# Building the constant masks inside the first conditioning block instead of in a block of their own

A Trainium2 kernel in raw Bass, reviewed for correctness before it was run.

## The reference

~~~python
import jax, jax.numpy as jnp
from jax import lax
import numpy as np
D_MODEL = 1024
BATCH = 1
SEQ = 512
DEPTH = 1
DEC_BATCH = 8
DEC_SEQ = 16
PAST_LEN = 512
CHUNK = 64
Q_BLOCK = 128
H_ATT = 8
HEAD_DIM = 64
D_ATT = H_ATT * HEAD_DIM
H_SSD = 8
SSD_HEAD_DIM = 64
D_SSD = H_SSD * SSD_HEAD_DIM
SSD_GROUPS = 2
HEADS_PER_GROUP = H_SSD // SSD_GROUPS
SSD_STATE = 64
CONV_W = 4
CONV_DIM = D_SSD + 2 * SSD_GROUPS * SSD_STATE
D_IN = 3 * D_ATT + D_SSD + CONV_DIM + H_SSD
N_KEYS = 128
N_EXPERTS = N_KEYS * N_KEYS
PEER_HEADS = 8
PEER_TOPK = 16
PEER_QDIM = 128
PEER_HALF = PEER_QDIM // 2
PEER_BLOCK = 256
EPS = 1e-6
kernel_name = "hybrid_stickbreak_ssd_peer_stream_step"
def rmsnorm(x, g):
    xf = x.astype(jnp.float32)
    return (xf * lax.rsqrt(jnp.mean(xf * xf, axis=-1, keepdims=True) + EPS) * g).astype(x.dtype)
def stick_breaking(q, k, v, q_pos, k_pos):
    z = jnp.einsum('bqhd,bkhd->bhqk', q, k).astype(jnp.float32) * (HEAD_DIM ** -0.5)
    valid = k_pos[None, :] < q_pos[:, None]
    log_keep = jnp.where(valid, jax.nn.log_sigmoid(-z), 0.0)
    after = lax.cumsum(log_keep, axis=3, reverse=True) - log_keep
    w = jnp.where(valid, jnp.exp(jax.nn.log_sigmoid(z) + after), 0.0)
    return jnp.einsum('bhqk,bkhd->bqhd', w.astype(v.dtype), v)
def ssd_scan(xs, dt, a, bm, cm, h0, q):
    b, l, g, kk, p = xs.shape
    nc = l // q
    xs = xs.reshape(b, nc, q, g, kk, p)
    dt = dt.reshape(b, nc, q, g, kk)
    bm = bm.reshape(b, nc, q, g, -1)
    cm = cm.reshape(b, nc, q, g, -1)
    cum = jnp.cumsum(dt * a, axis=2)
    causal = jnp.tril(jnp.ones((q, q), bool))
    seg = cum[:, :, :, None] - cum[:, :, None, :]
    decay = jnp.exp(jnp.where(causal[:, :, None, None], seg, -jnp.inf))
    xdt = xs * dt[..., None]
    cb = jnp.einsum('bctgn,bcsgn->bctsg', cm, bm)
    y_diag = jnp.einsum('bctsg,bctsgk,bcsgkp->bctgkp', cb, decay, xdt)
    to_end = jnp.exp(cum[:, :, -1:] - cum)
    chunk_states = jnp.einsum('bcsgn,bcsgk,bcsgkp->bcgkpn', bm, to_end, xdt)
    chunk_decay = jnp.exp(cum[:, :, -1])
    def step(h, inp):
        s, d = inp
        return d[..., None, None] * h + s, h
    h_fin, h_in = lax.scan(step, h0.astype(jnp.float32),
                           (jnp.moveaxis(chunk_states, 1, 0), jnp.moveaxis(chunk_decay, 1, 0)))
    h_in = jnp.moveaxis(h_in, 0, 1)
    y_off = jnp.einsum('bctgn,bcgkpn,bctgk->bctgkp', cm, h_in, jnp.exp(cum))
    return (y_diag + y_off).reshape(b, l, g, kk, p), h_fin
def peer_ffn(h, w_pq, sub_keys, u_tab, v_tab):
    b, l, d = h.shape
    n = b * l
    nb = -(-n // PEER_BLOCK)
    t = jnp.pad(h.reshape(n, d), ((0, nb * PEER_BLOCK - n), (0, 0))).reshape(nb, PEER_BLOCK, d)
    def block(xb):
        qh = (xb @ w_pq).reshape(PEER_BLOCK, PEER_HEADS, 2, PEER_HALF)
        s = jnp.einsum('thcd,ckd->thck', qh, sub_keys).astype(jnp.float32)
        s_top, i_top = lax.top_k(s, PEER_TOPK)
        cand = (s_top[:, :, 0, :, None] + s_top[:, :, 1, None, :]).reshape(PEER_BLOCK, PEER_HEADS, PEER_TOPK * PEER_TOPK)
        best, ci = lax.top_k(cand, PEER_TOPK)
        e = (jnp.take_along_axis(i_top[:, :, 0], ci // PEER_TOPK, axis=-1) * N_KEYS
             + jnp.take_along_axis(i_top[:, :, 1], ci % PEER_TOPK, axis=-1))
        gw = jax.nn.softmax(best, axis=-1).reshape(PEER_BLOCK, PEER_HEADS * PEER_TOPK)
        e = e.reshape(PEER_BLOCK, PEER_HEADS * PEER_TOPK)
        act = jax.nn.gelu(jnp.einsum('tkd,td->tk', u_tab[e], xb).astype(jnp.float32)) * gw
        return jnp.einsum('tk,tkd->td', act.astype(xb.dtype), v_tab[e])
    y = lax.map(block, t).reshape(nb * PEER_BLOCK, d)[:n]
    return y.reshape(b, l, d)
def _layer(x, c, k_past, v_past, ssm0, conv0, w_ada, b_ada, g_pre_mix, g_post_mix, g_pre_ffn,
           g_post_ffn, w_in, conv_w, conv_b, dt_bias, a_log, d_skip, g_attn_norm, g_ssd_norm,
           w_out, w_pq, sub_keys, u_tab, v_tab):
    b, l, _ = x.shape
    mod = jax.nn.silu(c) @ w_ada + b_ada
    sh1, sc1, gt1, sh2, sc2, gt2 = [m[:, None, :] for m in jnp.split(mod, 6, axis=-1)]
    h = rmsnorm(x, g_pre_mix) * (1 + sc1) + sh1
    proj = h @ w_in
    cuts = [D_ATT, 2 * D_ATT, 3 * D_ATT, 3 * D_ATT + D_SSD, 3 * D_ATT + D_SSD + CONV_DIM]
    q, k, v, z, xbc, dt_raw = jnp.split(proj, cuts, axis=-1)
    q = q.reshape(b, l, H_ATT, HEAD_DIM)
    k = k.reshape(b, l, H_ATT, HEAD_DIM)
    v = v.reshape(b, l, H_ATT, HEAD_DIM)
    if k_past is None:
        pos = jnp.arange(l)
        outs = [stick_breaking(q[:, s:s + Q_BLOCK], k[:, :s + Q_BLOCK], v[:, :s + Q_BLOCK],
                               pos[s:s + Q_BLOCK], pos[:s + Q_BLOCK])
                for s in range(0, l, Q_BLOCK)]
        o = jnp.concatenate(outs, axis=1)
    else:
        past = k_past.shape[1]
        k_all = jnp.concatenate([k_past.astype(k.dtype), k], axis=1)
        v_all = jnp.concatenate([v_past.astype(v.dtype), v], axis=1)
        o = stick_breaking(q, k_all, v_all, past + jnp.arange(l), jnp.arange(past + l))
    attn_o = rmsnorm(o.reshape(b, l, D_ATT), g_attn_norm)
    conv_in = jnp.concatenate([conv0.astype(xbc.dtype), xbc], axis=1)
    conv_new = conv_in[:, -(CONV_W - 1):]
    xbc = lax.conv_general_dilated(conv_in, conv_w.astype(conv_in.dtype), (1,), 'VALID',
                                   dimension_numbers=('NWC', 'WIO', 'NWC'),
                                   feature_group_count=CONV_DIM)
    xbc = jax.nn.silu(xbc + conv_b)
    xs, bm, cm = jnp.split(xbc, [D_SSD, D_SSD + SSD_GROUPS * SSD_STATE], axis=-1)
    xs = xs.reshape(b, l, SSD_GROUPS, HEADS_PER_GROUP, SSD_HEAD_DIM)
    bm = bm.reshape(b, l, SSD_GROUPS, SSD_STATE)
    cm = cm.reshape(b, l, SSD_GROUPS, SSD_STATE)
    dt = jax.nn.softplus((dt_raw + dt_bias).astype(jnp.float32)).reshape(b, l, SSD_GROUPS, HEADS_PER_GROUP)
    a = -jnp.exp(a_log.astype(jnp.float32)).reshape(SSD_GROUPS, HEADS_PER_GROUP)
    h0 = ssm0.reshape(b, SSD_GROUPS, HEADS_PER_GROUP, SSD_HEAD_DIM, SSD_STATE)
    chunk = CHUNK if l % CHUNK == 0 else l
    y, h_fin = ssd_scan(xs, dt, a, bm, cm, h0, chunk)
    y = y + d_skip.reshape(SSD_GROUPS, HEADS_PER_GROUP, 1) * xs
    ssd_o = rmsnorm((y.reshape(b, l, D_SSD) * jax.nn.silu(z)).astype(x.dtype), g_ssd_norm)
    mix = jnp.concatenate([attn_o, ssd_o], axis=-1) @ w_out
    x = x + gt1 * rmsnorm(mix, g_post_mix)
    h2 = rmsnorm(x, g_pre_ffn) * (1 + sc2) + sh2
    f = peer_ffn(h2, w_pq, sub_keys, u_tab, v_tab)
    x = x + gt2 * rmsnorm(f, g_post_ffn)
    ssm_new = h_fin.reshape(b, H_SSD, SSD_HEAD_DIM, SSD_STATE).astype(ssm0.dtype)
    return x, k, v, ssm_new, conv_new
def setup_inputs(seed: int = 0) -> dict:
    key = jax.random.key(seed)
    ks = jax.random.split(key, 32)
    f32 = jnp.float32
    def nrm(k, shape, scale):
        return jax.random.normal(k, shape, f32) * scale
    L = DEPTH
    dt0 = jnp.exp(jax.random.uniform(ks[20], (L, H_SSD), f32, np.log(1e-3), np.log(1e-1)))
    return {
        "x_prompt": nrm(ks[0], (BATCH, SEQ, D_MODEL), 1.0),
        "x_sample": nrm(ks[1], (DEC_BATCH, DEC_SEQ, D_MODEL), 1.0),
        "c_prompt": nrm(ks[2], (BATCH, D_MODEL), 1.0),
        "c_sample": nrm(ks[3], (DEC_BATCH, D_MODEL), 1.0),
        "cache_k": nrm(ks[4], (L, DEC_BATCH, PAST_LEN, H_ATT, HEAD_DIM), 1.0),
        "cache_v": nrm(ks[5], (L, DEC_BATCH, PAST_LEN, H_ATT, HEAD_DIM), 1.0),
        "state_ssm": nrm(ks[6], (L, DEC_BATCH, H_SSD, SSD_HEAD_DIM, SSD_STATE), 0.5),
        "state_conv": nrm(ks[7], (L, DEC_BATCH, CONV_W - 1, CONV_DIM), 1.0),
        "w_ada": nrm(ks[8], (L, D_MODEL, 6 * D_MODEL), 0.5 * D_MODEL ** -0.5),
        "b_ada": nrm(ks[9], (L, 6 * D_MODEL), 0.01),
        "g_pre_mix": 1.0 + nrm(ks[10], (L, D_MODEL), 0.05),
        "g_post_mix": 1.0 + nrm(ks[11], (L, D_MODEL), 0.05),
        "g_pre_ffn": 1.0 + nrm(ks[12], (L, D_MODEL), 0.05),
        "g_post_ffn": 1.0 + nrm(ks[13], (L, D_MODEL), 0.05),
        "w_in": nrm(ks[14], (L, D_MODEL, D_IN), D_MODEL ** -0.5),
        "conv_w": nrm(ks[15], (L, CONV_W, 1, CONV_DIM), CONV_W ** -0.5),
        "conv_b": nrm(ks[16], (L, CONV_DIM), 0.01),
        "dt_bias": dt0 + jnp.log(-jnp.expm1(-dt0)),
        "a_log": jnp.log(jax.random.uniform(ks[17], (L, H_SSD), f32, 1.0, 16.0)),
        "d_skip": 1.0 + nrm(ks[18], (L, H_SSD), 0.05),
        "g_attn_norm": 1.0 + nrm(ks[19], (L, D_ATT), 0.05),
        "g_ssd_norm": 1.0 + nrm(ks[21], (L, D_SSD), 0.05),
        "w_out": nrm(ks[22], (L, D_ATT + D_SSD, D_MODEL), (D_ATT + D_SSD) ** -0.5),
        "w_pq": nrm(ks[23], (L, D_MODEL, PEER_HEADS * PEER_QDIM), D_MODEL ** -0.5),
        "sub_keys": nrm(ks[24], (L, 2, N_KEYS, PEER_HALF), PEER_HALF ** -0.5),
        "u_tab": nrm(ks[25], (L, N_EXPERTS, D_MODEL), D_MODEL ** -0.5),
        "v_tab": nrm(ks[26], (L, N_EXPERTS, D_MODEL), D_MODEL ** -0.5),
    }
def reference(x_prompt, x_sample, c_prompt, c_sample, cache_k, cache_v, state_ssm, state_conv,
              w_ada, b_ada, g_pre_mix, g_post_mix, g_pre_ffn, g_post_ffn, w_in, conv_w, conv_b,
              dt_bias, a_log, d_skip, g_attn_norm, g_ssd_norm, w_out, w_pq, sub_keys, u_tab, v_tab):
    bp = x_prompt.shape[0]
    xp, xq = x_prompt, x_sample
    kp, vp, sp, cp, kq, vq, sq, cq = [], [], [], [], [], [], [], []
    for i in range(DEPTH):
        lw = (w_ada[i], b_ada[i], g_pre_mix[i], g_post_mix[i], g_pre_ffn[i], g_post_ffn[i],
              w_in[i], conv_w[i], conv_b[i], dt_bias[i], a_log[i], d_skip[i], g_attn_norm[i],
              g_ssd_norm[i], w_out[i], w_pq[i], sub_keys[i], u_tab[i], v_tab[i])
        ssm_zero = jnp.zeros((bp, H_SSD, SSD_HEAD_DIM, SSD_STATE), xp.dtype)
        conv_zero = jnp.zeros((bp, CONV_W - 1, CONV_DIM), xp.dtype)
        xp, k1, v1, s1, c1 = _layer(xp, c_prompt, None, None, ssm_zero, conv_zero, *lw)
        xq, k2, v2, s2, c2 = _layer(xq, c_sample, cache_k[i], cache_v[i], state_ssm[i], state_conv[i], *lw)
        kp.append(k1); vp.append(v1); sp.append(s1); cp.append(c1)
        kq.append(k2); vq.append(v2); sq.append(s2); cq.append(c2)
    return (xp, xq, jnp.stack(kp), jnp.stack(vp), jnp.stack(sp), jnp.stack(cp),
            jnp.stack(kq), jnp.stack(vq), jnp.stack(sq), jnp.stack(cq))
_drawn_inputs = setup_inputs
def setup_inputs(seed=0):
    import zlib
    import numpy as np
    out = dict(_drawn_inputs(seed))
    spreads = {}
    factors = {'g_post_ffn': 3.926, 'conv_b': 3.235}
    for name, (base, spread) in spreads.items():
        noise = np.random.default_rng([zlib.crc32(name.encode()), seed]).standard_normal(out[name].shape)
        drawn = base * np.exp(spread * noise) if base else spread * noise
        out[name] = __import__('jax').numpy.asarray(drawn.astype(out[name].dtype))
    for name, factor in factors.items():
        out[name] = (out[name] * factor).astype(out[name].dtype)
    return out
~~~

## The kernel before

This version passed the check below.

Parts that the change does not touch are left out, as marked.

~~~python
from contextlib import ExitStack, contextmanager
import numpy as np
import concourse.bass as bass
from concourse import mybir
F32 = mybir.dt.float32
F32R = mybir.dt.float32r
BF16 = mybir.dt.bfloat16
U32 = mybir.dt.uint32
ALU = mybir.AluOpType
ACT = mybir.ActivationFunctionType
AX = mybir.AxisListType.X
ds = bass.ds
P = 128
D = 1024
KD = D // P
SEQ = 512
NSEQ, LSEQ = 8, 16
NT = 5
TOK = NT * P
HALF = TOK // 2
PAST = 512
H, HD = 8, 64
NCOND = 1 + NSEQ
ADA = 6 * D
CW = 4
SEGP = CW - 1 + SEQ
SEGS = CW - 1 + LSEQ
CONVW = SEGP + NSEQ * SEGS
CONVO = CONVW - (CW - 1)
NKEY = 128
TOPK = 16
EPS = 1e-6
FAR = -1e30
class Memory:
    pass
def next_at(nc):
    return -(-nc.sbuf_base // 32) * 32
def spread(ap, axis, n):
    shape = list(ap.shape)
    shape.insert(axis, n)
    return ap.unsqueeze(axis).broadcast_to(shape)
def build_constants(nc, m, sem, sb):
    m.upto = sb("upto", [P, 2, P])
    m.later = sb("later", [P, 2, P])
    m.same = sb("same", [P, P])
    m.hide_ssd = sb("hide_ssd", [P, 2, P])
    filled, built = sem("const_filled"), sem("const_built")
    hidden = sem("const_hidden")
    with nc.Block() as block:
        @block.gpsimd
        def _(pool):
            pool.memset(m.ident[:, :], 0.0).then_inc(filled, 1)
            pool.memset(m.mhalf[:, :], -0.5).then_inc(filled, 1)
            pool.memset(m.same[:, :], 1.0).then_inc(filled, 1)
            for t in (m.upto, m.later):
                pool.memset(t[:, :, :], 1.0).then_inc(filled, 1)
            pool.wait_ge(filled, 5)
            done = 0
            def keep(view, compare, base, pattern, by_row, fill=0.0):
                nonlocal done
                pool.affine_select(out=view, in_=view, compare_op=compare, fill=fill, base=base,
                                   pattern=pattern, channel_multiplier=by_row).then_inc(built, 1)
                done += 1
            keep(m.ident[:, :], ALU.not_equal, 0, [[-1, P]], 1, 1.0)
            keep(m.upto[:, :, :], ALU.is_ge, 0, [[0, 2], [1, P]], -1)
            keep(m.later[:, :, :], ALU.is_gt, 0, [[0, 2], [-1, P]], 1)
            blocks = (m.same[:, :], m.upto[:, 1, :], m.later[:, 1, :])
            pool.wait_ge(built, done)
            for v in blocks:
                keep(v, ALU.is_ge, 0, [[-LSEQ, NSEQ], [0, LSEQ]], 1)
            pool.wait_ge(built, done)
            for v in blocks:
                keep(v, ALU.is_ge, LSEQ - 1, [[LSEQ, NSEQ], [0, LSEQ]], -1)
            m.n_built = done
        @block.vector
        def _(dve):
            dve.wait_ge(built, m.n_built)
            dve.tensor_scalar(m.hide_ssd[:, :, :], m.upto[:, :, :], -1.0, -FAR, ALU.add, ALU.mult).then_inc(hidden, 1)
CPAD = 32
NQ = P // CPAD
def condition(nc, m, T, sem, sb, ps, x):
    NCH = 2 * D // 512
    ORDER = (0, 2, 1, 3)
    cT = sb("cT", [P, KD, NCOND])
    wa = sb("wa", [P, NCH, KD, 512])
    row = sb("mod_row", [P, NCH, 512])
    gcol, bcol = sb("gcol", [P, KD]), sb("bcol", [P, 2, KD])
    junk = sb("junk1", [P, 2, D])
    colp = ps("mod_col_ps", [P, 512])
    acc = ps("mod_ps", [P, 2, 512])
    pr, sa = ps("n1_ps", [P, 2, 512]), ps("n1_ps_s", [P, 2, 512])
    small_in, wa_in = sem("mod_small_in"), [sem(f"wa_in{s}") for s in range(NCH)]
    x_in = [sem(f"x_in{t}") for t in range(NT)]
    padded, sel_done, silu_done = sem("mod_padded"), sem("mod_sel"), sem("mod_silu")
    chunk_done, row_done, col_done, scaled = sem("mod_chunk"), sem("mod_row"), sem("mod_cols"), sem("mod_scaled")
    squared, mean, rstd, normed = (sem("n1" + n) for n in ("_sq", "_mean", "_rstd", "_normed"))
    turned, taken, applied = sem("n1_turned"), sem("n1_taken"), sem("n1_applied")
    dst = m.hT
    with nc.Block() as block:
        @block.sync
        def _(sp):
            for t in range(NT):
                sp.dma_start(x[:, t, :], T["x"][t * P:(t + 1) * P, :]).then_inc(x_in[t], 16)
            for i, n in enumerate(ORDER):
                sp.dma_start(wa[:, n, :, :], T["w_ada"][n]).then_inc(wa_in[i], 16)
        @block.gpsimd
        def _(pool):
            pool.memset(m.silu_c[:, :, :], 0.0).then_inc(padded, 1)
            pool.memset(m.sel[:, :], 0.0).then_inc(padded, 1)
            pool.wait_ge(mean, 1)
            pool.tensor_tensor(m.rstd[:, :], m.stat[:, :], m.mhalf[:, 0:NT], ALU.pow).then_inc(rstd, 1)
        @block.scalar
        def _(act):
            act.dma_start(cT[:, :, :], T["cT"]).then_inc(small_in, 16)
            act.dma_start(bcol[:, :, :], T["b_cols"][:, 0:2, :]).then_inc(small_in, 16)
            act.dma_start(gcol[:, :], T["g_pre_mix"]).then_inc(small_in, 16)
            act.wait_ge(small_in, 48)
            act.wait_ge(padded, 1)
            act.activation(m.silu_c[:, :, 0:NCOND], cT[:, :, :], ACT.Silu).then_inc(silu_done, 1)
            for t in range(NT):
                act.wait_ge(x_in[t], 16)
                if t >= 2:
                    act.wait_ge(squared, t - 1)
                act.activation(junk[:, t % 2, :], x[:, t, :], ACT.Square, accum_out=m.stat[:, t:t + 1]).then_inc(squared, 1)
            for k in range(KD):
                act.wait_ge(turned, k + 1)
                act.copy(dst[:, k, 0:SEQ], pr[:, k % 2, :])
                act.copy(dst[:, k, SEQ:], sa[:, k % 2, 0:P]).then_inc(taken, 1)
        @block.tensor
        def _(pe):
            def chunk(i):
                n = ORDER[i]
                pe.wait_ge(wa_in[i], 16)
                if i >= 2:
                    pe.wait_ge(row_done, i - 1)
                condition_chunk(pe, m, acc[:, i % 2, :], wa[:, n, :, :]).then_inc(chunk_done, 1)
            pe.wait_ge(silu_done, 1)
            chunk(0)
            pe.wait_ge(normed, NT)
            for k in range(KD):
                if k >= 2:
                    pe.wait_ge(taken, k - 1)
                for t in range(NT):
                    out = pr[:, k % 2, t * P:(t + 1) * P] if t < NT - 1 else sa[:, k % 2, 0:P]
                    mm = pe.transpose(out, x[:, t, k * P:(k + 1) * P], m.ident[:, :])
                mm.then_inc(turned, 1)
            pe.wait_ge(sel_done, 1)
            for i in range(1, NCH):
                chunk(i)
                if i % 2:
                    pe.wait_ge(row_done, i + 1)
                    condition_columns(pe, m, colp, row, i // 2).then_inc(col_done, 1)
        @block.vector
        def _(dve):
            dve.wait_ge(padded, 2)
            dve.tensor_reduce(m.sel[:, 0:NCOND], m.ident[:, :].rearrange("p (j c) -> p c j", j=NQ)[:, 0:NCOND, :],
                              AX, ALU.add).then_inc(sel_done, 1)
            def take_row(i):
                dve.wait_ge(chunk_done, i + 1)
                dve.tensor_copy(row[:, ORDER[i], :], acc[:, i % 2, :]).then_inc(row_done, 1)
            dve.wait_ge(squared, NT)
            dve.tensor_scalar(m.stat[:, :], m.stat[:, :], 1.0 / D, EPS, ALU.mult, ALU.add).then_inc(mean, 1)
            dve.wait_ge(rstd, 1)
            for t in range(NT):
                dve.tensor_scalar(x[:, t, :], x[:, t, :], m.rstd[:, t:t + 1], None, ALU.mult).then_inc(normed, 1)
            dve.wait_ge(small_in, 48)
            for q in range(2):
                take_row(2 * q)
                take_row(2 * q + 1)
                dve.wait_ge(col_done, q + 1)
                take_columns(dve, m, colp, bcol, gcol, 0, q, scaled)
                dve.wait_ge(taken, 4 * q + 4)
                dve.wait_ge(scaled, 3 * q + 3)
                for k in range(4 * q, 4 * q + 4):
                    dve.tensor_scalar(dst[:, k, 0:SEQ], dst[:, k, 0:SEQ], m.scale[:, 0, k, 0:1], m.shift[:, 0, k, 0:1],
                                      ALU.mult, ALU.add).then_inc(applied, 1)
                for step, v, op in ((0, m.scale, ALU.mult), (1, m.shift, ALU.add)):
                    if step:
                        dve.wait_ge(applied, 6 * q + 5)
                    by_seq = dst[:, 4 * q:4 * q + 4, SEQ:].rearrange("p k (b i) -> p k b i", b=NSEQ)
                    dve.tensor_tensor(by_seq, by_seq, spread(v[:, 0, 4 * q:4 * q + 4, 1:NCOND], 3, LSEQ), op
                                      ).then_inc(applied, 1)
def condition_chunk(pe, m, out, w):
    for k in range(KD):
        j = k % NQ
        mm = pe.matmul(out[CPAD * j:CPAD * (j + 1), :], m.silu_c[:, k, :], w[:, k, :], start=(k < NQ), stop=(k >= KD - NQ))
    return mm
def condition_columns(pe, m, colp, row, half):
    for j in range(2):
        for k in range(4 * half, 4 * half + 4):
            at = (j * KD + k) * NCOND
            mm = pe.matmul(colp[:, at:at + NCOND], row[:, 2 * j + half, (k % 4) * P:(k % 4 + 1) * P], m.sel[:, 0:NCOND],
                           start=True, stop=True)
    return mm
def take_columns(dve, m, colp, bcol, gcol, which, half, scaled):
    ks = slice(4 * half, 4 * half + 4)
    v = colp[:, 0:2 * KD * NCOND].rearrange("p (a k c) -> p a k c", a=2, k=KD)
    done = 3 * half
    dve.tensor_tensor(m.shift[:, which, ks, :], v[:, 0, ks], spread(bcol[:, 0, ks], 2, NCOND), ALU.add).then_inc(scaled, 1)
    dve.tensor_tensor(m.scale[:, which, ks, :], v[:, 1, ks], spread(bcol[:, 1, ks], 2, NCOND), ALU.add).then_inc(scaled, 1)
    dve.wait_ge(scaled, done + 2)
    dve.scalar_tensor_tensor(m.scale[:, which, ks, :], m.scale[:, which, ks, :], 1.0, spread(gcol[:, ks], 2, NCOND),
                             ALU.add, ALU.mult).then_inc(scaled, 1)
def ada_chunk(T, n):
    return T["w_ada"][n] if isinstance(n, int) else T["w_ada"][ds(n, 1)].rearrange("a p k n -> (a p) k n")
def norm_to_columns(nc, m, sem, ps, name, loaded, src, dst, which, ahead):
    ss = m.stat
    pr = ps(name + "_ps", [P, 2, 512])
    sa = ps(name + "_ps_s", [P, 2, 512])
    squared, mean, rstd, normed = (sem(name + x) for x in ("_sq", "_mean", "_rstd", "_normed"))
    turned, turned_s, out_p, out_s = (sem(name + x) for x in ("_tp", "_ts", "_op", "_os"))
    with nc.Block() as block:
        @block.sync
        def _(sp):
            ahead(sp)
        @block.scalar
        def _(act):
            for t in range(NT):
                if loaded is not None:
                    act.wait_ge(loaded[t], 16)
                if t >= 2:
                    act.wait_ge(squared, t - 1)
                act.activation(m.junk[:, t % 2, :], src[:, t, :], ACT.Square, accum_out=ss[:, t:t + 1]).then_inc(squared, 1)
        @block.gpsimd
        def _(pool):
            pool.wait_ge(mean, 1)
            pool.tensor_tensor(m.rstd[:, :], ss[:, :], m.mhalf[:, 0:NT], ALU.pow).then_inc(rstd, 1)
        @block.vector
        def _(dve):
            dve.wait_ge(squared, NT)
# ... lines 231 to 234 left out
            for k in range(KD):
# ... lines 236 to 238 left out
                if k % 4 == 3:
                    q = k // 4
                    dve.wait_ge(turned_s, q + 1)
                    d4 = dst[:, 4 * q:4 * q + 4, SEQ:TOK].rearrange("p k (b i) -> p k b i", b=NSEQ)
                    s4 = sa[:, q, :].rearrange("p (k b i) -> p k b i", k=4, b=NSEQ)
                    for kk in range(4):
                        dve.tensor_tensor(d4[:, kk], s4[:, kk],
                                          spread(m.scale[:, which, 4 * q + kk, 1:NCOND], 2, LSEQ),
                                          ALU.mult).then_inc(out_s, 1)
                    dve.wait_ge(out_s, 8 * q + 4)
                    for kk in range(4):
                        dve.tensor_tensor(d4[:, kk], d4[:, kk],
                                          spread(m.shift[:, which, 4 * q + kk, 1:NCOND], 2, LSEQ),
                                          ALU.add).then_inc(out_s, 1)
        @block.tensor
        def _(pe):
            pe.wait_ge(normed, NT)
            for k in range(KD):
                if k >= 2:
                    pe.wait_ge(out_p, k - 1)
                for t in range(NT - 1):
                    mm = pe.transpose(pr[:, k % 2, t * P:(t + 1) * P], src[:, t, k * P:(k + 1) * P], m.ident[:, :])
                mm.then_inc(turned, 1)
                mm = pe.transpose(sa[:, k // 4, (k % 4) * P:(k % 4 + 1) * P], src[:, NT - 1, k * P:(k + 1) * P],
                                  m.ident[:, :])
                if k % 4 == 3:
                    mm.then_inc(turned_s, 1)
class SplitRing:
    def __init__(self, sem, name, blocks, sb=None, memory=None):
        self.blocks = blocks
        if memory is None:
            self.raw, self.high, self.low = (sb(name + "_raw", [P, 2, KD, P]), sb(name + "_high", [P, 2, KD, P], F32R),
# ... lines 271 to 275 left out
    def load(self, eng, n, s, first=False):
        if not first:
            eng.wait_ge(self.high_done, n - 1)
            eng.wait_ge(self.low_done, n - 1)
        src = self.blocks[n] if isinstance(n, int) else self.blocks[ds(n, 1)].rearrange("a p k c -> (a p) k c")
        eng.dma_start(self.raw[:, s, :, :], src).then_inc(self.came[s], 16)
    def split_low(self, eng, n, s):
        eng.wait_ge(self.high_done, n + 1)
        eng.tensor_tensor(self.low[:, s, :, :], self.raw[:, s, :, :], self.high[:, s, :, :].bitcast(F32), ALU.subtract
                          ).then_inc(self.low_done, 1)
def column_products(nc, sem, ps, name, ring, n_blocks, src, high, low, sink, ahead=None, behind=None):
    acc = ps(name + "_acc", [P, 2, 2, 512])
    made, taken = sem(name + "_made"), sem(name + "_taken")
    src_high, src_low = sem(name + "_src_high"), sem(name + "_src_low")
    with nc.Block() as block:
        @block.sync
        def _(sp):
            if ahead is not None:
                ahead(sp)
            with sp.Fori(1, n_blocks // 2) as i:
                for s in range(2):
                    ring.load(sp, i * 2 + s, s)
        @block.vector
        def _(dve):
            def split(n, s, first=False):
# ... lines 301 to 340 left out
def project(nc, m, T, sem, sb, ring, psctx):
# ... lines 342 to 357 left out
    def load_rows(sp):
# ... lines 359 to 361 left out
        sp.dma_start(wz[:, :, :], T["w_vz"][:, :, 512:]).then_inc(rows_in, 16)
    with psctx() as pp, scope(nc.sbuf_tensor) as tmp:
        high, low = tmp("hT_high", [P, KD, TOK], F32R), tmp("hT_low", [P, KD, TOK], F32R)
        column_products(nc, sem, pp, "proj", ring, 14, m.hT, high, low, sink, load_rows)
    vz_made, vz_taken, dt_made, dt_taken = sem("vz_made"), sem("vz_taken"), sem("dt_made"), sem("dt_taken")
    conv, conv_ready, out_done = sem("conv_step"), sem("conv_sum"), sem("proj_out")
    zeroed, silu_done = sem("pad_zero"), sem("conv_silu")
    with psctx() as pp, nc.Block() as block:
        acc = pp("vz_ps", [P, 2, 2, 512])
        dtp = pp("dt_ps", [P, 512])
        @block.sync
        def _(sp):
# ... lines 374 to 392 left out
        def _(pe):
# ... lines 394 to 406 left out
            mm.then_inc(dt_made, 1)
        @block.vector
        def _(dve):
            dve.memset(m.xpad[:, :, 0:CW - 1], 0.0).then_inc(zeroed, 1)
# ... lines 411 to 434 left out
def scan(nc, m, T, sem, sb, ps):
    NCH = 4 * D // 512
# ... lines 437 to 443 left out
    GATE_AT = (2 * D, 2 * D + 512, 5 * D, 5 * D + 512)
# ... lines 445 to 455 left out
    cdec = sb("cdec", [P, H, NSEQ])
    CTm = sb("CTm", [P, NSEQ * (P + LSEQ)])
    Bm = sb("Bm", [P, NSEQ, P])
    sst = sb("sst", [P, NSEQ, 512])
    misc, ada = ps("scan_misc", [P, 512]), ps("mod2_ps", [P, 512])
    rows = ps("scan_rows", [P, H, P])
    xsP, yd, yo, S = (ps(n, [P, 512]) for n in ("scan_xs", "scan_yd", "scan_yo", "scan_S"))
    cs, cb, bP = misc[:, 0:16], misc[:, 16:272].rearrange("p (g t) -> p g t", g=2), misc[:, 272:400]
    Spair = (S, xsP)
# ... lines 465 to 474 left out
    NP = NT - 1
    def own(v, g):
        return v[64 * g:64 * g + 64, :, g * 256:(g + 1) * 256]
    with nc.Block() as block:
        @block.sync
        def _(eng):
# ... lines 481 to 507 left out
            eng.wait_ge(st_out, 64)
        @block.gpsimd
        def _(pool):
            pool.memset(ba[:, :], 0.0).then_inc(ba_zero, 1)
# ... lines 512 to 517 left out
            def stage(i, sampled):
# ... lines 519 to 521 left out
                if sampled:
                    pool.tensor_copy(xt[:, :, :].rearrange("p j (b i) -> p j b i", b=NSEQ),
                                     m.xc[:, :, SEGP:].rearrange("p j (b i) -> p j b i", b=NSEQ)[:, :, :, 0:LSEQ]
                                     ).then_inc(staged, 1)
                else:
# ... lines 527 to 543 left out
            pool.wait_ge(masked, 2)
            diagonal = CTm[:, :].rearrange("p (b x) -> p b x", b=NSEQ)[:, :, 0:LSEQ]
            pool.tensor_copy(diagonal, xt[:, 5, :].rearrange("p (b i) -> p b i", b=NSEQ)).then_inc(masked, 1)
        @block.tensor
        def _(pe):
# ... lines 549 to 553 left out
            def tile(i, sampled, first):
                w = 1 if sampled else 0
                pe.wait_ge(staged, i * 5 + 6)
                if not first:
                    pe.wait_ge(y_step, i * 3)
                pe.matmul(cs[:, 0:H], m.upto[:, w, :], das[:, :], start=True, stop=True)
                pe.matmul(cs[:, H:], m.later[:, w, :], das[:, :], start=True, stop=True).then_inc(cum_made, 1)
                for h in range(H):
                    mm = pe.matmul(rows[:, h, :], das[:, h:h + 1].broadcast_to([P, P]), m.upto[:, w, :],
                                   start=True, stop=True)
                mm.then_inc(rows_made, 1)
                pe.wait_ge(seg_step, i * 4 + 1)
                pe.matmul(cb, xt[:, 4, :], CTg[:, :, :], start=True, stop=True)
                for j in range(4):
                    pe.transpose(xsP[:, j * P:(j + 1) * P], xt[:, j, :], m.ident[:, :])
                pe.transpose(bP, xt[:, 4, :], m.ident[:, :]).then_inc(cb_made, 1)
                if not sampled:
                    chunk(i, 0, first)
# ... lines 572 to 634 left out
        def _(dve):
# ... lines 636 to 644 left out
            def tile(i, sampled, first):
# ... lines 646 to 654 left out
                if sampled:
                    dve.tensor_copy(lastc[:, :, :], rows[:, :, LSEQ - 1:P:LSEQ]).then_inc(seg_step, 1)
                else:
                    dve.tensor_copy(lastc[:, :, 0], rows[:, :, P - 1]).then_inc(seg_step, 1)
# ... lines 659 to 734 left out
def attend(nc, m, T, sem, sb, psctx):
    NP, NU, NB = 4, 6, 4
    SC, CAP = HD ** -0.5, 40.0
    WP, WS, KS = 2560, NB * (PAST + LSEQ), PAST + LSEQ
# ... lines 739 to 742 left out
    NG = len(groups)
    NV = 3
# ... lines 745 to 768 left out
    with psctx() as ps, nc.Block() as block:
        zP, tP, oP = ps("att_zP", [P, WP]), ps("att_tP", [P, 2, 512]), ps("att_oP", [P, 512])
        @block.sync
        def _(sp):
# ... lines 773 to 776 left out
            def load_new(u):
                for b in batch(u):
                    sp.dma_start(vnew[0:LSEQ, b % NB, :], m.vN[b * LSEQ:(b + 1) * LSEQ, NP, :]).then_inc(vnew_in, 16)
            for b in range(NB):
                load_k(b)
# ... lines 782 to 802 left out
        def _(pool):
            pool.memset(hide[:, :], CAP).then_inc(zeroed, 1)
            pool.tensor_scalar(corner[:, :], m.later[:, 0, :], -1.0, -FAR, ALU.add, ALU.mult).then_inc(zeroed, 1)
            pool.memset(keep[:, :], 1.0).then_inc(zeroed, 1)
            pool.memset(keep_s[:, :], 1.0).then_inc(zeroed, 1)
            pool.memset(spare[:, 2048:3072], 0.0).then_inc(zeroed, 1)
            pool.wait_ge(zeroed, 5)
            ends = sorted(at + (t + 1) * P for (g, t), at in segments.items())
            for e in ends:
                pool.tensor_scalar(hide[:, e - P:e], corner[:, :], CAP, None, ALU.add).then_inc(built, 1)
            for e in ends:
                pool.memset(keep[:, e - 1:e], 0.0).then_inc(built, 1)
            pool.memset(keep_s[:, KS - 1:WS:KS], 0.0).then_inc(built, 1)
            for g in range(2):
                r = slice(64 * g, 64 * g + 64)
                pool.wait_ge(built, 17)
                if g:
                    pool.wait_ge(q_ready, g)
# ... lines 821 to 915 left out
        def _(act):
# ... lines 917 to 928 left out
            for u in range(NU):
                act.wait_ge(arg_done, u + 1)
                act.activation(z[u % 3][:, 0:width(u)], z[u % 3][:, 0:width(u)], ACT.Exp).then_inc(w_done, 1)
                for n in range(NG):
# ... lines 933 to 936 left out
                    if u >= NP and n == NB:
                        act.copy(wT[0:LSEQ, n, :], tP[0:LSEQ, c % 2, :]).then_inc(t_taken, 1)
                    else:
                        act.copy(wT[:, n, :], tP[:, c % 2, :]).then_inc(t_taken, 1)
# ... lines 941 to 948 left out
        def _(dve):
            dve.tensor_reduce(seen16[:, :], m.later[:, 1, :].rearrange("p (b j) -> p j b", b=NSEQ), AX, ALU.add
                              ).then_inc(half_done, 1)
            dve.tensor_reduce(by_head[:, :], m.ident[:, :].rearrange("p (h q) -> p h q", h=H), AX, ALU.add).then_inc(half_done, 1)
            dve.wait_ge(half_done, 2)
            dve.tensor_scalar(hide16[:, :], seen16[:, :], -1.0, -FAR, ALU.add, ALU.mult).then_inc(half_done, 1)
            dve.wait_ge(half_done, 3)
            dve.tensor_scalar(hide16[:, :], hide16[:, :], CAP, None, ALU.add).then_inc(half_done, 1)
            dve.tensor_reduce(half[:, :], by_head[:, :].rearrange("p (k g) -> p g k", g=2), AX, ALU.add).then_inc(half_done, 1)
            dve.wait_ge(built, 17)
            def take(u):
                dve.wait_ge(z_made, u + 1)
                if u >= 3:
                    dve.wait_ge(t_made, turn_of(u - 3) + NG)
                if u < NP:
                    dve.scalar_tensor_tensor(z[u % 3][:, 0:WP], zP[:, :], SC, hide[:, :], ALU.mult, ALU.min).then_inc(z_taken, 1)
                else:
                    to = z[u % 3][:, 0:WS].rearrange("p (b k) -> p b k", b=NB)
# ... lines 967 to 997 left out
class Residual:
    def __init__(self, sem, sb, name, base, g_post, gate, keep, gates, post=None):
        self.gates = gates
        self.post = sb(name + "_post", [P, D]) if post is None else post
        self.base, self.g_post, self.gate, self.keep = base, g_post, gate, keep
        self.came, self.base_in = sem(name + "_ld"), [sem(f"{name}_base{t}") for t in range(NT)]
    def load(self, sp, T):
        sp.dma_start(self.post[:, :], self.g_post.partition_broadcast(P)).then_inc(self.came, 16)
        sp.dma_start(self.gates[:, 0, :], T["gates"][self.gate, 0].partition_broadcast(P)).then_inc(self.came, 16)
        for b in range(NSEQ):
            sp.dma_start(self.gates[b * LSEQ:(b + 1) * LSEQ, 1, :],
                         T["gates"][self.gate, b + 1].partition_broadcast(LSEQ)).then_inc(self.came, 16)
        for t in range(NT):
            sp.dma_start(self.keep[t], self.base[t * P:(t + 1) * P, :]).then_inc(self.base_in[t], 16)
def add_residual(nc, m, sem, name, res, src, store, junk):
    gates, post, keep = res.gates, res.post, res.keep
# ... lines 1014 to 1016 left out
    with nc.Block() as block:
        @block.sync
        def _(sp):
            for t in range(NT):
                sp.wait_ge(step, 2 * t + 2)
                sp.dma_start(store[t * P:(t + 1) * P, :], keep[t]).then_inc(stored, 16)
            sp.wait_ge(stored, 16 * NT)
        @block.scalar
# ... lines 1025 to 1031 left out
        def _(pool):
            pool.wait_ge(mean, 1)
            pool.tensor_tensor(m.rstd[:, :], m.stat[:, :], m.mhalf[:, 0:NT], ALU.pow).then_inc(rstd, 1)
        @block.vector
        def _(dve):
# ... lines 1037 to 1042 left out
            for t in range(NT):
# ... lines 1044 to 1046 left out
                dve.wait_ge(base_in[t], 16)
                dve.tensor_tensor(keep[t], keep[t], src[t], ALU.add).then_inc(step, 1)
def mixer_columns(nc, m, T, sem, sb, ps, oT, junk, ahead):
    NH = 2 * NT
# ... lines 1051 to 1055 left out
    with nc.Block() as block:
# ... lines 1057 to 1069 left out
        def _(pool):
            pool.wait_ge(mean, 1)
            pool.tensor_tensor(rstd[:, :], stat[:, :], m.mhalf[:, :], ALU.pow).then_inc(rooted, 1)
        @block.vector
        def _(dve):
# ... lines 1075 to 1160 left out
HT = 32
NHT = SEQ // HT
GB = 4
NGR = NKEY // GB
ND = NT - 1
NY = 2 * ND
NS_BLOCKS, TOPB, STEPB = 8, (0, 14, 13, 13, 12), 16
END = NKEY - NS_BLOCKS - sum(TOPB) - ND * STEPB
SLOTS = H * TOPK
NGAT = 4
UN = 8
NW = 3
EV = UN // 4
STEPS = P // UN
HS = HT // UN
PER_STEP = SLOTS // (ND * STEPS)
class Wide:
    def __init__(self, nc, sb):
        self.v, self.a = sb("s_vr", [P, GB, D]), sb("s_ar", [P, GB, SEQ])
        self.rows = sb("gather_rows", [P, NGAT, D])
        self.gate_at = next_at(nc)
        self.gate = sb("token_gates", [P, 2 * NKEY, HT])
def experts(nc, m, T, sem, sb, psctx, wide):
    NG = 2 * H
# ... lines 1185 to 1231 left out
    NA, NB, NCC = 5 * NG + 1, 5 * H + 3, 12
# ... lines 1233 to 1241 left out
    with psctx() as ps:
# ... lines 1243 to 1246 left out
        with nc.Block() as block:
            @block.gpsimd
            def _(pool):
                pool.iota(iota[:, :, :], pattern=[[1, NKEY], [0, 2]], base=0, channel_multiplier=0,
                          allow_small_or_imprecise_dtypes=True).then_inc(setup, 1)
                pool.iota(iota16[:, :], pattern=[[1, TOPK]], base=0, channel_multiplier=0,
                          allow_small_or_imprecise_dtypes=True).then_inc(setup, 1)
                pool.memset(skb[:, :, :], 0.0).then_inc(zeroed, 1)
# ... lines 1255 to 1343 left out
            def _(pe):
                def scores(r, part):
# ... lines 1346 to 1352 left out
                    mm.then_inc(s_made, 1)
                def hidden(n):
                    slot = n % 2
                    pe.wait_ge(u.low_done, n + 1)
# ... lines 1357 to 1391 left out
                for n in range(NS_BLOCKS):
                    hidden(n)
                scores(1, 0)
                hidden(NS_BLOCKS)
                scores(1, 1)
                for r in range(1, NT):
                    for n in range(top_block(r) + (r == 1), step_block(r, 0)):
                        if n == step_block(r, 0) - 1:
                            pe.wait_ge(stepC, (r + 1) * NCC)
                            for c in range(3):
                                mm = pe.transpose(tP[:, c * P:(c + 1) * P], picks[:, c, :, :].rearrange("p h r -> p (h r)"),
                                                  m.ident[:, :])
                            mm.then_inc(t_made, 1)
                        hidden(n)
                    for q in range(STEPS):
                        if q < 2 and r + 1 < NT:
                            if q == 0:
                                pe.wait_ge(t_taken, r)
                            scores(r + 1, q)
                        hidden(step_block(r, q))
                        token_step((r - 1) * STEPS + q)
                for n in range(last_step + 1, NKEY):
                    hidden(n)
                pe.wait_ge(s_taken, 2 * NT)
                pe.wait_ge(t_taken, ND)
# ... lines 1417 to 1423 left out
            def _(act):
# ... lines 1425 to 1499 left out
                with act.Fori(1, NGR) as g:
                    for j in range(GB):
                        value_high(g * GB + j, j, g * 16 + 16)
                        gated_high(g * GB + j, j)
            @block.vector
            def _(dve):
                dve.wait_ge(setup, 2)
# ... lines 1507 to 1632 left out
                    one_hots(r)
                weigh_values(0)
                dve.wait_ge(slot_gelu, 1)
                dve.tensor_tensor(slot_a[:, :], slot_a[:, :], slot_w[:, :], ALU.mult).then_inc(slot_ready, 1)
                dve.wait_ge(slot_ready, 1)
                dve.wait_ge(u.low_done, NKEY)
                for n in range(1, NKEY):
                    weigh_values(n)
                    add_row(n - 1)
                add_row(SLOTS - 1)
                dve.wait_ge(row_used, SLOTS)
                dve.tensor_tensor(own[:, 0, :], own[:, 0, :], own[:, 1, :], ALU.add).then_inc(own_done, 1)
        src = [yP[:, 2 * t:2 * t + 2, :].rearrange("p a n -> p (a n)") for t in range(ND)] + [own[:, 0, :]]
        add_residual(nc, m, sem, "res2", res, src, T["y_out"], junk)
@contextmanager
def scope(alloc):
    with ExitStack() as stack:
        yield lambda name, shape, dt=F32: stack.enter_context(alloc(name, shape, dt))
def program(nc, T):
    with ExitStack() as whole:
        def sem(name):
            return nc.alloc_semaphore(name=name)
        def recycle(since):
            nc.clear_and_free_semaphores(nc.allocated_since(since))
            nc.all_engine_barrier()
        def sb(name, shape, dt=F32):
            return whole.enter_context(nc.sbuf_tensor(name, shape, dt))
        def sbctx():
            return scope(nc.sbuf_tensor)
        def psctx():
            return scope(nc.psum_tensor)
        m = Memory()
        none_yet = nc.snapshot_sems()
        m.ident, m.mhalf = sb("ident", [P, P]), sb("mhalf", [P, 2 * NT])
        m.scale, m.shift = sb("scale", [P, 2, KD, NCOND]), sb("shift", [P, 2, KD, NCOND])
        m.stat, m.rstd = sb("stat", [P, NT]), sb("rstd", [P, NT])
        m.oN_at = next_at(nc)
        m.oN = sb("oN", [P, NT, D])
        with sbctx() as s2:
            build_constants(nc, m, sem, s2)
            m.qkT = s2("qkT", [P, 8, TOK])
            m.silu_c, m.sel = s2("silu_c", [P, KD, CPAD]), s2("sel", [P, CPAD])
            m.xc = s2("xc", [P, 6, CONVW])
            m.vN, m.zN = s2("vN", [P, NT, 512]), s2("zN", [P, NT, 512])
            m.dt = s2("dt", [P, NT, H])
            m.a_log, m.d_skip = s2("a_log", [P, H]), s2("d_skip", [P, H])
            with sbctx() as s3:
                m.hT = s3("hT", [P, KD, TOK])
                x = m.qkT[:, :, :].rearrange("p k t -> p (k t)").rearrange("p (t d) -> p t d", t=NT)
                with sbctx() as s4, psctx() as pp:
                    condition(nc, m, T, sem, s4, pp, x)
                ring = SplitRing(sem, "proj_w", T["w_cols"], s3)
                m.xpad = s3("xpad", [P, 6, CONVW])
                m.conv_w, m.conv_b = s3("conv_w", [P, 6, CW]), s3("conv_b", [P, 6])
                m.dt_bias = s3("dt_bias", [P, H])
                project(nc, m, T, sem, s3, ring, psctx)
            with sbctx() as s3, psctx() as pp:
                scan(nc, m, T, sem, s3, pp)
            with sbctx() as s3:
                attend(nc, m, T, sem, s3, psctx)
        recycle(none_yet)
        with sbctx() as s1:
            wide = Wide(nc, s1)
            m.u = SplitRing(sem, "u", T["uT"], s1)
            m.h2h_at = next_at(nc)
            m.h2h = s1("h2h", [P, KD, TOK], F32R)
            m.h2l_at = next_at(nc)
            m.h2l = s1("h2l", [P, KD, TOK], F32R)
            m.qhT_at = next_at(nc)
            m.qhT = s1("qhT", [P, KD, TOK])
            with sbctx() as s3:
                mix(nc, m, T, sem, s3, psctx, wide)
            with sbctx() as s3:
                experts(nc, m, T, sem, s3, psctx, wide)
INS = dict(x=[TOK, D], cT=[P, KD, NCOND], w_ada=[ADA // 512, P, KD, 512], b_ada=[ADA], b_cols=[P, 6, KD], g_pre_mix=[P, KD], g_pre_ffn=[P, KD],
           w_cols=[14, P, KD, P], w_vz=[P, KD, 1024 + H], state_conv=[P, 6, NSEQ, CW - 1], conv_w=[P, 6, CW],
           conv_b=[P, 6], dt_bias=[H], a_log=[H], d_skip=[H],
           state_ssm=[P, NSEQ, 256], g_mix=[P, KD], cache_kT=[NSEQ, P, 4, PAST], cache_v=[NSEQ, PAST, 512],
           w_out=[D, D], g_post_mix=[D], g_post_ffn=[D], w_pq=[8, P, KD, P], sub_keys=[P, NKEY],
           uT=[NKEY, P, KD, P], u_rows=[NKEY, P, D], v_tab=[NKEY, P, D])
OUTS = dict(kT_out=[P, 4, TOK], v_out=[TOK, 512], conv_out=[P, 6, NCOND, CW - 1], ssm_out=[P, NCOND, 256], y_out=[TOK, D])
SCRATCH = dict(gates=[2, NCOND, D], G=[NHT, P, NKEY, HT], HG=[NKEY, P, SEQ], x1=[TOK, D], past_o=[P, NSEQ, HD])
def layout(x_prompt, x_sample, c_prompt, c_sample, cache_k, cache_v, state_ssm, state_conv, w_ada, b_ada, g_pre_mix,
           g_post_mix, g_pre_ffn, g_post_ffn, w_in, conv_w, conv_b, dt_bias, a_log, d_skip, g_attn_norm, g_ssd_norm,
           w_out, w_pq, sub_keys, u_tab, v_tab):
    def col_blocks(w):
        return w.reshape(KD, P, -1, P).transpose(2, 1, 0, 3)
    def by_column(g):
        return g.reshape(-1, P).T
    w = w_in[0]
# ... lines 1723 to 1742 left out
def unlayout(r):
# ... lines 1744 to 1747 left out
    c = np.ascontiguousarray
    return (c(y[:SEQ]).reshape(1, SEQ, D), c(y[SEQ:]).reshape(NSEQ, LSEQ, D),
            c(k[:SEQ]).reshape(1, 1, SEQ, H, HD), c(v[:SEQ]).reshape(1, 1, SEQ, H, HD), c(ssm[None, :1]), c(conv[None, :1]),
            c(k[SEQ:]).reshape(1, NSEQ, LSEQ, H, HD), c(v[SEQ:]).reshape(1, NSEQ, LSEQ, H, HD), c(ssm[None, 1:]),
            c(conv[None, 1:]))
def build(nc):
    T = {}
    for name, shape in INS.items():
        T[name] = nc.dram_tensor("in_" + name, shape, F32, kind="ExternalInput").ap()
    for name, shape in OUTS.items():
        T[name] = nc.dram_tensor("out_" + name, shape, F32, kind="ExternalOutput").ap()
    for name, shape in SCRATCH.items():
        T[name] = nc.dram_tensor("scratch_" + name, shape, F32).ap()
# ... lines 1761 to 1770 left out
~~~

## The change

The identity, triangular and block masks were built in a separate block that every engine had to finish before conditioning could start. The change turns that code into a `Constants` object: `fill` runs on GpSimd and `hide` on the Vector engine, both inside the block of `condition`. The loads of `x` and `w_ada`, the SiLU and the first matmul chunk can then overlap with mask building. Engines that need the identity early wait on the `built` semaphore, and `hide_ssd` is computed after the first half of the modulation has been applied.

~~~diff
--- before.py
+++ after.py
@@ -38,48 +38,46 @@
 def spread(ap, axis, n):
     shape = list(ap.shape)
     shape.insert(axis, n)
     return ap.unsqueeze(axis).broadcast_to(shape)
-def build_constants(nc, m, sem, sb):
-    m.upto = sb("upto", [P, 2, P])
-    m.later = sb("later", [P, 2, P])
-    m.same = sb("same", [P, P])
-    m.hide_ssd = sb("hide_ssd", [P, 2, P])
-    filled, built = sem("const_filled"), sem("const_built")
-    hidden = sem("const_hidden")
-    with nc.Block() as block:
-        @block.gpsimd
-        def _(pool):
-            pool.memset(m.ident[:, :], 0.0).then_inc(filled, 1)
-            pool.memset(m.mhalf[:, :], -0.5).then_inc(filled, 1)
-            pool.memset(m.same[:, :], 1.0).then_inc(filled, 1)
-            for t in (m.upto, m.later):
-                pool.memset(t[:, :, :], 1.0).then_inc(filled, 1)
-            pool.wait_ge(filled, 5)
-            done = 0
-            def keep(view, compare, base, pattern, by_row, fill=0.0):
-                nonlocal done
-                pool.affine_select(out=view, in_=view, compare_op=compare, fill=fill, base=base,
-                                   pattern=pattern, channel_multiplier=by_row).then_inc(built, 1)
-                done += 1
-            keep(m.ident[:, :], ALU.not_equal, 0, [[-1, P]], 1, 1.0)
-            keep(m.upto[:, :, :], ALU.is_ge, 0, [[0, 2], [1, P]], -1)
-            keep(m.later[:, :, :], ALU.is_gt, 0, [[0, 2], [-1, P]], 1)
-            blocks = (m.same[:, :], m.upto[:, 1, :], m.later[:, 1, :])
-            pool.wait_ge(built, done)
-            for v in blocks:
-                keep(v, ALU.is_ge, 0, [[-LSEQ, NSEQ], [0, LSEQ]], 1)
-            pool.wait_ge(built, done)
-            for v in blocks:
-                keep(v, ALU.is_ge, LSEQ - 1, [[LSEQ, NSEQ], [0, LSEQ]], -1)
-            m.n_built = done
-        @block.vector
-        def _(dve):
-            dve.wait_ge(built, m.n_built)
-            dve.tensor_scalar(m.hide_ssd[:, :, :], m.upto[:, :, :], -1.0, -FAR, ALU.add, ALU.mult).then_inc(hidden, 1)
+class Constants:
+    def __init__(self, sem, sb, m):
+        m.upto = sb("upto", [P, 2, P])
+        m.later = sb("later", [P, 2, P])
+        m.same = sb("same", [P, P])
+        m.hide_ssd = sb("hide_ssd", [P, 2, P])
+        self.m = m
+        self.filled, self.built, self.hidden = sem("const_filled"), sem("const_built"), sem("const_hidden")
+        self.n_built = 0
+    def fill(self, pool):
+        m, filled, built = self.m, self.filled, self.built
+        pool.memset(m.ident[:, :], 0.0).then_inc(filled, 1)
+        pool.memset(m.mhalf[:, :], -0.5).then_inc(filled, 1)
+        pool.memset(m.same[:, :], 1.0).then_inc(filled, 1)
+        for t in (m.upto, m.later):
+            pool.memset(t[:, :, :], 1.0).then_inc(filled, 1)
+        pool.wait_ge(filled, 5)
+        def keep(view, compare, base, pattern, by_row, fill=0.0):
+            pool.affine_select(out=view, in_=view, compare_op=compare, fill=fill, base=base,
+                               pattern=pattern, channel_multiplier=by_row).then_inc(built, 1)
+            self.n_built += 1
+        keep(m.ident[:, :], ALU.not_equal, 0, [[-1, P]], 1, 1.0)
+        keep(m.upto[:, :, :], ALU.is_ge, 0, [[0, 2], [1, P]], -1)
+        keep(m.later[:, :, :], ALU.is_gt, 0, [[0, 2], [-1, P]], 1)
+        blocks = (m.same[:, :], m.upto[:, 1, :], m.later[:, 1, :])
+        pool.wait_ge(built, self.n_built)
+        for v in blocks:
+            keep(v, ALU.is_ge, 0, [[-LSEQ, NSEQ], [0, LSEQ]], 1)
+        pool.wait_ge(built, self.n_built)
+        for v in blocks:
+            keep(v, ALU.is_ge, LSEQ - 1, [[LSEQ, NSEQ], [0, LSEQ]], -1)
+    def hide(self, dve):
+        m = self.m
+        dve.wait_ge(self.built, self.n_built)
+        dve.tensor_scalar(m.hide_ssd[:, :, :], m.upto[:, :, :], -1.0, -FAR, ALU.add, ALU.mult).then_inc(self.hidden, 1)
 CPAD = 32
 NQ = P // CPAD
-def condition(nc, m, T, sem, sb, ps, x):
+def condition(nc, m, T, sem, sb, ps, x, constants):
     NCH = 2 * D // 512
     ORDER = (0, 2, 1, 3)
     cT = sb("cT", [P, KD, NCOND])
     wa = sb("wa", [P, NCH, KD, 512])
@@ -106,8 +104,9 @@
         @block.gpsimd
         def _(pool):
             pool.memset(m.silu_c[:, :, :], 0.0).then_inc(padded, 1)
             pool.memset(m.sel[:, :], 0.0).then_inc(padded, 1)
+            constants.fill(pool)
             pool.wait_ge(mean, 1)
             pool.tensor_tensor(m.rstd[:, :], m.stat[:, :], m.mhalf[:, 0:NT], ALU.pow).then_inc(rstd, 1)
         @block.scalar
         def _(act):
@@ -135,8 +134,9 @@
                     pe.wait_ge(row_done, i - 1)
                 condition_chunk(pe, m, acc[:, i % 2, :], wa[:, n, :, :]).then_inc(chunk_done, 1)
             pe.wait_ge(silu_done, 1)
             chunk(0)
+            pe.wait_ge(constants.built, 1)
             pe.wait_ge(normed, NT)
             for k in range(KD):
                 if k >= 2:
                     pe.wait_ge(taken, k - 1)
@@ -152,8 +152,9 @@
                     condition_columns(pe, m, colp, row, i // 2).then_inc(col_done, 1)
         @block.vector
         def _(dve):
             dve.wait_ge(padded, 2)
+            dve.wait_ge(constants.built, 1)
             dve.tensor_reduce(m.sel[:, 0:NCOND], m.ident[:, :].rearrange("p (j c) -> p c j", j=NQ)[:, 0:NCOND, :],
                               AX, ALU.add).then_inc(sel_done, 1)
             def take_row(i):
                 dve.wait_ge(chunk_done, i + 1)
@@ -179,8 +180,10 @@
                         dve.wait_ge(applied, 6 * q + 5)
                     by_seq = dst[:, 4 * q:4 * q + 4, SEQ:].rearrange("p k (b i) -> p k b i", b=NSEQ)
                     dve.tensor_tensor(by_seq, by_seq, spread(v[:, 0, 4 * q:4 * q + 4, 1:NCOND], 3, LSEQ), op
                                       ).then_inc(applied, 1)
+                if q == 0:
+                    constants.hide(dve)
 def condition_chunk(pe, m, out, w):
     for k in range(KD):
         j = k % NQ
         mm = pe.matmul(out[CPAD * j:CPAD * (j + 1), :], m.silu_c[:, k, :], w[:, k, :], start=(k < NQ), stop=(k >= KD - NQ))
@@ -1668,9 +1671,9 @@
         m.stat, m.rstd = sb("stat", [P, NT]), sb("rstd", [P, NT])
         m.oN_at = next_at(nc)
         m.oN = sb("oN", [P, NT, D])
         with sbctx() as s2:
-            build_constants(nc, m, sem, s2)
+            constants = Constants(sem, s2, m)
             m.qkT = s2("qkT", [P, 8, TOK])
             m.silu_c, m.sel = s2("silu_c", [P, KD, CPAD]), s2("sel", [P, CPAD])
             m.xc = s2("xc", [P, 6, CONVW])
             m.vN, m.zN = s2("vN", [P, NT, 512]), s2("zN", [P, NT, 512])
@@ -1679,9 +1682,9 @@
             with sbctx() as s3:
                 m.hT = s3("hT", [P, KD, TOK])
                 x = m.qkT[:, :, :].rearrange("p k t -> p (k t)").rearrange("p (t d) -> p t d", t=NT)
                 with sbctx() as s4, psctx() as pp:
-                    condition(nc, m, T, sem, s4, pp, x)
+                    condition(nc, m, T, sem, s4, pp, x, constants)
                 ring = SplitRing(sem, "proj_w", T["w_cols"], s3)
                 m.xpad = s3("xpad", [P, 6, CONVW])
                 m.conv_w, m.conv_b = s3("conv_w", [P, 6, CW]), s3("conv_b", [P, 6])
                 m.dt_bias = s3("dt_bias", [P, H])
~~~

## The check

The check is the build for the chip, then a run in the instruction-level simulator with its race detector on. The run must end, and the outputs must be finite and agree with the reference within bounds. The ways it can end:

A. it passes
B. a data race: two accesses to the same memory (SBUF, PSUM or DRAM) that nothing orders, a PSUM bank conflict among them
C. a semaphore race: a wait that different increments can meet, or an increment or clear that is not ordered with a wait and can change what the wait sees
D. deadlock or hang: instructions wait on each other for ever, whether the build finds the cycle, the simulator stops, or the run times out
E. NaN or inf turns up in an output or on the way
F. wrong values: finite, but they differ from the reference by more than the check allows
G. a read of memory that was never written or still holds another tile's data, or an access out of bounds
H. the build refuses the kernel: no space, an operand or instruction that the hardware rules do not allow, or a check of the builder such as low-precision accumulation
I. the chip stops the program with an error

## The review, before the run

The main risk is that a block boundary has been removed. Every reader of a constant inside `condition` now needs its own ordering.

**`m.ident`.** GpSimd writes it with a memset, then with an `affine_select` after `pool.wait_ge(filled, 5)`. That select is the first instruction to increment `built`.
- The first reader is the DVE reduction into `m.sel`. It is now preceded by `dve.wait_ge(constants.built, 1)`.
- The second reader is the PE transposes. They are preceded by `pe.wait_ge(constants.built, 1)`.
- `chunk(0)` runs before that PE wait, but it reads only `silu_c` and `wa`.
- Later chunks read the same two tensors. `condition_columns` reads `m.sel` behind `sel_done`.

**Meaning of `built >= 1`.** This place deserves the least trust. Three selects (`ident`, `upto`, `later`) increment `built` with no wait between them, so value 1 must mean `ident`. They run on one engine in program order. The passing version already relies on the same form: two GpSimd memsets increment `padded` back to back, and ACT writes `silu_c` after `act.wait_ge(padded, 1)`. No other engine increments `built`.

**`m.mhalf`.** The reader is the GpSimd `pow` that produces `rstd`. Its memset is one of the five counted by `filled`, and GpSimd itself waits for 5 inside `fill` before reaching the `pow`.

**`m.upto`, `m.later`, `m.same`.** The in-place selects are staged as before. Three run first, then a wait for 3, three more, a wait for 6, and the last three bring `built` to 9. The second and third passes each touch a view that an earlier pass wrote, and each is behind a wait.

**`hide_ssd`.** `hide` waits for `self.n_built`, which is read when the vector body is traced. The gpsimd body stands earlier in the block, so the value is 9; the old code relied on the same order through `m.n_built`. The counter starts at 0, and `fill` is called once. The output is first needed in `scan`, after the end of this block. `hidden` had no waiter before either.

**Block end.** The old code relied on the end of a block to order the masks before their readers in later blocks. The end of `condition` now serves the same purpose. DVE has also waited for all nine selects by then.

**Deadlock.** GpSimd does both pads and all of `fill` before it waits on `mean`, and nothing in `fill` depends on another engine. DVE waits for `padded` 2 and `built` 1, then `squared` 5, then signals `mean`. GpSimd answers with `rstd`, DVE gives `normed` 5, and PE proceeds. The wait for 9 in `hide` is met before GpSimd ever blocks on `mean`. There is no cycle.

**Counts on DVE.** `hide` increments only `hidden`. `applied` still gains 4 + 2 per half, so the waits at 5 and 11 hold. `scaled` still reaches 3 and 6. The `take_row` waits on `chunk_done` and the PE waits on `row_done` are unchanged.

**Memory.** The four mask tensors are allocated in `s2` at the same point and in the same order, so addresses do not move. The early `x` load lands in `qkT`, a separate allocation. PSUM use in `condition` remains 1 + 2 + 2 + 2 = 7 banks.

**Semaphores.** The same three are allocated at the same place after `none_yet`. None is cleared before `recycle`, which follows `attend`.

**Build and Python.** `Constants(sem, s2, m)` matches `__init__(self, sem, sb, m)`. `condition` receives `constants` at its only visible call. The inner `keep` updates an attribute, so it needs no `nonlocal`. The method `hide` and the attribute `hidden` do not collide.

**Numerics.** Each constant is produced by the same instructions with the same operands.

Chances: A 94%, B 2%, C 2%, D 0.5%, E 0.2%, F 0.3%, G 0.3%, H 0.5%, I 0.2%.

Forecast: A.

## The result

The version passed the check. It also gave the right result on a Trainium2 chip.

## Which parts matter

Each of these was run through the same check:

- the change without its part at lines 139 to 139 (from `pe.wait_ge(normed, NT)`) of the kernel before: passed the check

## Why

The change removes a block boundary, so each reader of a constant inside `condition` needs another ordering.

**`m.ident` to the Vector engine.** GpSimd fills it, waits on `filled` at 5, then runs the `not_equal` select, the first of nine to increment `built`. The Vector engine now has `dve.wait_ge(constants.built, 1)` before the reduction into `m.sel`. Its older wait, `dve.wait_ge(padded, 2)`, covers only the `silu_c` and `sel` memsets. Without the new wait, nothing shown would order the reduction after the select. No run removed this wait.

**Why 1 means `ident`.** Three selects run without a wait between them. The GPSIMD Engine Reference in the Trainium skill says an instruction completes when all eight cores have finished, and each core takes instructions in order. The `upto` select therefore cannot complete before the `ident` select. Putting another select ahead of `ident` in `fill` would have made the value 1 mean something else.

**`m.ident` to TensorE.** The change adds `pe.wait_ge(constants.built, 1)` before `pe.wait_ge(normed, NT)`. The run without the new wait passed, so it is not what keeps the transposes right. Two chains already lead there:
- The Vector engine passes its own `built` wait before it can issue the scalings that increment `normed`.
- GpSimd passes `pool.wait_ge(built, self.n_built)` at 3 and at 6 before the `pow` that increments `rstd`. The Vector engine waits for `rstd` before those same scalings.

The later `m.sel` reads by `condition_columns` have `pe.wait_ge(sel_done, 1)`.

**`m.mhalf`.** Its memset is one of the five behind `pool.wait_ge(filled, 5)`, and the `pow` comes later on the same engine. Its order rests on where `constants.fill(pool)` stands.

**That position also avoids a hang.** In code order, GpSimd runs `fill` and then `pool.wait_ge(mean, 1)`. The Vector engine waits for `built` near its head, and only further down signals `mean`. With `fill` placed after the `mean` wait, GpSimd would wait for the Vector engine and the Vector engine for GpSimd. That variant was not run.

**`hide_ssd`.** `hide` waits for `self.n_built`, read while the vector body is traced. The GpSimd body stands earlier in the block, so the value is 9. Were the vector body traced first, the value would be 0, and the wait in `hide` would hold nothing back; the order of its read of `upto` would then rest on earlier waits such as the one on `rstd`. That was not run either. `hide` increments only `hidden`, so the waits on `applied` at 5 and 11 keep their counts (4 + 2 per half).

**Later blocks.** `hidden` has no waiter in the code shown, before or after. The old version also left later readers to the end of a block. Now the end of the `condition` block has that role, and it precedes `project`, `scan` and `attend`.

**Not settled.** No run removes either of the Vector engine's two waits on `built`. They also show no timing, so the gain from overlapping the loads with the mask building is unmeasured.

## On a chip

A simulator pass leaves open whether the chip's own timing, such as the eight GpSimd cores drifting apart between consecutive instructions, exposes an ordering that the model grants; the GPSIMD Engine Reference in the Trainium skill describes that drift. Here the in-place selects on a shared view have waits between them in `fill`, and the version also gave the right result on a Trainium2 chip, though a right result does not show every interleaving.

## The review in hindsight

The forecast was right. The deciding step was to list each constant's readers inside `condition` and to name a wait for each. With it came the deadlock walk, which places `fill` before the wait on `mean`.

One omission, not an error, is that the review put the transposes behind `pe.wait_ge(constants.built, 1)` and did not say that this wait is redundant. Its own chain, "DVE waits for `padded` 2 and `built` 1 ... DVE gives `normed` 5, and PE proceeds", already carries the order, and the run without the line passed.

"The wait for 9 in `hide` is met before GpSimd ever blocks on `mean`" is too strong. GpSimd waits for 6, issues the last three selects and moves on, so they may still be running. The conclusion stands, because those three depend on nothing else.

The meaning of `built` at 1 was argued from program order on one engine and from an earlier pattern that passed. The all-cores completion rule, with each core taking instructions in order, is the firmer ground.

## What to carry to other kernels

When set-up work moves from a block of its own into a working block, list every reader in that block and find a wait or a chain of waits for each. Check also that the set-up stands ahead of any wait on an engine that needs its result. A chain through another engine's semaphore can carry the order, and each of its links has to be checked: here the version without a direct wait before the transposes passed the check, and `normed` at 5 already implied `built` at 1. Where a wait's count comes from a Python counter, check that the incrementing body is traced first.
